# A change to a kernel

A Trainium2 kernel in raw Bass. Each change is traced through the code before it is run; then its result is given, and at the end why.

## The inputs

From the reference program:

~~~python
D_MODEL = 1024
BATCH = 1
SEQ = 512
DEPTH = 2
HEAD_DIM = 64
MLA_HEADS = 8
MLA_NOPE = 64
MLA_ROPE = 32
MLA_V = 64
MLA_Q_LORA = 384
MLA_KV_LORA = 256
ROPE_THETA = 10000.0
MOBA_HEADS = 8
MOBA_BLOCK = 256
MOBA_TOPK = 3
MOBA_QCHUNK = 32
SB_HEADS = 16
Q_BLOCK = 128
NUM_BUCKETS = 32
MAX_DISTANCE = 128
RMS_EPS = 1e-6
D_FF = -(-8 * D_MODEL // (3 * 256)) * 256
N_EVEN = (DEPTH + 1) // 2
N_ODD = DEPTH // 2
AB_IN = MLA_Q_LORA + MLA_KV_LORA + MLA_ROPE + 3 * MOBA_HEADS * HEAD_DIM
AB_OUT = MLA_HEADS * MLA_V + MOBA_HEADS * HEAD_DIM
SB_WIDTH = SB_HEADS * HEAD_DIM
kernel_name = 'hybrid_mla_moba_stickbreaking'
_drawn_inputs = setup_inputs
def setup_inputs(seed: int = 0) -> dict:
    key = jax.random.key(seed)
    ks = jax.random.split(key, 17)
    def nrm(k, shape, fan_in):
        return jax.random.normal(k, shape, jnp.float32) * (fan_in ** -0.5)
    def gain(k, shape):
        return 1.0 + 0.05 * jax.random.normal(k, shape, jnp.float32)
    return {
        'x': jax.random.normal(ks[0], (BATCH, SEQ, D_MODEL), jnp.float32),
        'mix_pre_g': gain(ks[1], (DEPTH, D_MODEL)),
        'mix_post_g': gain(ks[2], (DEPTH, D_MODEL)),
        'ffn_pre_g': gain(ks[3], (DEPTH, D_MODEL)),
        'ffn_post_g': gain(ks[4], (DEPTH, D_MODEL)),
        'ab_w_in': nrm(ks[5], (N_EVEN, D_MODEL, AB_IN), D_MODEL),
        'mla_q_norm_g': gain(ks[6], (N_EVEN, MLA_Q_LORA)),
        'mla_w_uq': nrm(ks[7], (N_EVEN, MLA_Q_LORA, MLA_HEADS * (MLA_NOPE + MLA_ROPE)), MLA_Q_LORA),
        'mla_kv_norm_g': gain(ks[8], (N_EVEN, MLA_KV_LORA)),
        'mla_w_ukv': nrm(ks[9], (N_EVEN, MLA_KV_LORA, MLA_HEADS * (MLA_NOPE + MLA_V)), MLA_KV_LORA),
        'ab_w_out': nrm(ks[10], (N_EVEN, AB_OUT, D_MODEL), AB_OUT),
        'rel_bias': 0.5 * jax.random.normal(ks[11], (NUM_BUCKETS, MOBA_HEADS), jnp.float32),
        'sb_w_qkv': nrm(ks[12], (N_ODD, D_MODEL, 3 * SB_WIDTH), D_MODEL),
        'sb_w_out': nrm(ks[13], (N_ODD, SB_WIDTH, D_MODEL), SB_WIDTH),
        'ffn_w_gate_up': nrm(ks[14], (DEPTH, D_MODEL, 2 * D_FF), D_MODEL),
        'ffn_w_down': nrm(ks[15], (DEPTH, D_FF, D_MODEL), D_FF),
    }
def setup_inputs(seed=0):
    import zlib
    import numpy as np
    out = dict(_drawn_inputs(seed))
    spreads = {}
    factors = {}
    for name, (base, spread) in spreads.items():
        noise = np.random.default_rng([zlib.crc32(name.encode()), seed]).standard_normal(out[name].shape)
        drawn = base * np.exp(spread * noise) if base else spread * noise
        out[name] = jnp.asarray(drawn.astype(out[name].dtype))
    for name, factor in factors.items():
        out[name] = (out[name] * factor).astype(out[name].dtype)
    return out
~~~

## The kernel

This version passes the check below. Parts that the changes do not touch are left out, as marked.

~~~python
import math
from contextlib import ExitStack
import numpy as np
import concourse.bass as bass
from concourse import mybir
F32 = mybir.dt.float32
F32R = mybir.dt.float32r
BF16 = mybir.dt.bfloat16
ALU = mybir.AluOpType
ACT = mybir.ActivationFunctionType
P = 128
T = 512
# ... lines 13 to 15 left out
FF = 2816
# ... lines 17 to 19 left out
HD = 64
# ... lines 21 to 23 left out
MLA_QH = HD + ROPE
MLA_SCALE = float(MLA_QH) ** -0.5
SCALE = float(HD) ** -0.5
# ... lines 27 to 32 left out
ROW_AT = {3: 0, 2: 512, 0: 896, 1: 1024}
COL_AT = {0: 0, 1: 512, 3: 896, 2: 1024}
# ... lines 35 to 86 left out
def bass_hybrid_two_layers(nc, x, mix_pre_g, mix_post_g, ffn_pre_g, ffn_post_g, ab_w_in,
# ... lines 88 to 95 left out
    order = {it[:3]: n for n, it in enumerate(items)}
    split_order = {}
    for it in items:
        if it[0] not in ("mv", "bv"):
            split_order[it[:3]] = len(split_order)
    inner_order = {}
    for it in items:
        if not it[5]:
            inner_order[it[:3]] = len(inner_order)
    def slots_of_step(hh):
        p, e = hh // 2, hh % 2
        if e:
            vt = groups[p + 1][-1] if p + 1 < len(groups) else None
            return [vt] + (groups[p + 2][0:2] if p + 2 < len(groups) else [None, None])
        if p + 1 >= len(groups):
            return [None] * 3
        g = groups[p + 1]
        return g[2:5] if len(g) == 6 else [g[2], None, None]
    ctx = ExitStack()
    with ctx:
        def sem(name):
            return ctx.enter_context(nc.semaphore(name))
        def sb(stack, name, shape, dt=F32):
            return stack.enter_context(nc.sbuf_tensor(name, shape, dt))
        hT = sb(ctx, "residual", [P, KD, T])
        with ExitStack() as s:
            h_tok = sb(s, "h_tokens", [P, KD, T])
        uh = sb(ctx, "u_hi", [P, KD, T], F32R)
        with ExitStack() as s:
            F = sb(s, "block_out", [P, KD, T])
        ul = sb(ctx, "u_lo", [P, KD, T], F32R)
        raw = sb(ctx, "w_raw", [P, NSLOT, 1024])
        wh = sb(ctx, "w_hi", [P, NSLOT, 1024], F32R)
        wl = sb(ctx, "w_lo", [P, NSLOT, 1024], F32R)
        ident = sb(ctx, "ident", [P, P])
        ones = sb(ctx, "ones", [P, P])
        tri_f = sb(ctx, "tri_f", [P, P])
        negtri = sb(ctx, "negtri", [P, P], F32R)
        negones = sb(ctx, "negones", [P, P], F32R)
        identb = sb(ctx, "identb", [P, P], BF16)
# ... lines 136 to 144 stand in the diff
        rinv = sb(ctx, "rinv", [P, TT])
        ssx = sb(ctx, "ssx", [P, TT])
        eps_t = sb(ctx, "eps", [P, 1])
        with ExitStack() as at0:
            vh = sb(at0, "v_hi", [P, 2, TT, 192], F32R)
            vl = sb(at0, "v_lo", [P, 2, TT, 192], F32R)
            oAh = sb(at0, "oA_hi", [P, 4, T], F32R)
            oAl = sb(at0, "oA_lo", [P, 4, T], F32R)
            logits = sb(at0, "logits", [P, 2, CW])
            pth = sb(at0, "probsT_hi", [P, CW], F32R)
            ptl = sb(at0, "probsT_lo", [P, CW], F32R)
            mx = sb(at0, "row_max", [P, 2, TT])
            nmx = sb(at0, "neg_max", [P, 2, TT])
            den = sb(at0, "den", [P, 2, TT])
            rden = sb(at0, "rden", [P, 2, TT])
            with ExitStack() as s:
                xt = sb(s, "x_tokens", [P, TT, D])
                junk = sb(s, "x_squares", [P, D])
                graw = sb(s, "gain_rows", [G_ROWS, P])
            with ExitStack() as s:
                sb(s, "below_x", [P, TT * D + D + P])
                hot = sb(s, "onehot", [NBUCKET + 1, 640])
                rb = sb(s, "rel_bias_rows", [NBUCKET + 1, 8])
            with ExitStack() as s:
                mq = [sb(s, f"mla_{n}", [P, 3, T], F32R) for n in ("q_hi", "q_lo", "k_hi", "k_lo")]
                cqh = sb(s, "cq_hi", [P, KQ, T], F32R)
                cql = sb(s, "cq_lo", [P, KQ, T], F32R)
                ckh = sb(s, "ckv_hi", [P, KKV, T], F32R)
                ckl = sb(s, "ckv_lo", [P, KKV, T], F32R)
                cs = sb(s, "cos_sin", [P, 2, T])
                cmask = sb(s, "causal", [P, T])
                r_q = sb(s, "r_q", [P, T])
                r_kv = sb(s, "r_kv", [P, T])
                rt = sb(s, "rope_tmp", [P, 2, T])
            with ExitStack() as s:
                oBh = sb(s, "oB_hi", [P, 4, T], F32R)
                oBl = sb(s, "oB_lo", [P, 4, T], F32R)
                bias = sb(s, "bias", [P, 2, T])
                sb(s, "below_moba_qk", [P, 2, T])
                bq = [sb(s, f"moba_{n}", [P, 2, T], F32R) for n in ("q_hi", "q_lo", "k_hi", "k_lo")]
        with ExitStack() as s:
            hidh = sb(s, "hidden_hi", [P, KF, T], F32R)
            hidl = sb(s, "hidden_lo", [P, KF, T], F32R)
            gs = sb(s, "gate", [P, 3, T])
            us = sb(s, "up", [P, 3, T])
        with ExitStack() as s:
# ... lines 191 to 197 stand in the diff
            wf = sb(s, "stick", [P, CW])
            swh = sb(s, "stick_hi", [P, 2, CW], F32R)
            swl = sb(s, "stick_lo", [P, 2, CW], F32R)
        ps = ctx.enter_context(nc.psum_tensor("banks", [P, 8, T], F32))
        brow = logits[0:8, 0, 0:640]
        def bank(b):
            return ps[:, b, :]
        def banks(b):
            return ps[:, b:b + 3, :].rearrange("p b n -> p (b n)")
        SC, PT, O_BANK, P_BANK = banks(0), banks(3), 6, 7
        ZB = [banks(0), banks(3)]
        oh = [oAh[:, n, :] for n in range(4)] + [oBh[:, n, :] for n in range(4)]
        ol = [oAl[:, n, :] for n in range(4)] + [oBl[:, n, :] for n in range(4)]
        raw_in = [sem(f"raw_in{n}") for n in range(NSLOT)]
        ukv_in = [sem(f"ukv_in{n}") for n in range(2)]
        w_hi, w_lo, w_used = sem("w_hi_done"), sem("w_lo_done"), sem("w_used")
        consts_ready = sem("consts_ready")
        tri_ready = sem("tri_ready")
        tri_r_ready = sem("tri_rounded")
        x_in = [sem(f"x_in{n}") for n in range(TT)]
        gains_in, tables_in, bias_in_sbuf = sem("gains_in"), sem("tables_in"), sem("bias_tables_in")
        gains_tr, gains_ready = sem("gains_transposed"), sem("gains_ready")
        x_tr, h_ready = sem("x_transposed"), sem("h_copied")
        uh_ready, u_ready = sem("u_hi_ready"), sem("u_ready")
        ssx_ready = sem("x_square_sums")
        sq_last = sem("last_squares")
        st_sum, st_rms, st_rinv = sem("stat_sums"), sem("stat_rms"), sem("stat_rinv")
        st_diag, st_bc, st_r = sem("stat_diag"), sem("stat_spread"), sem("stat_r_ready")
        sq_ready, sq_added = sem("squares_ready"), sem("squares_added")
        in_scaled = sem("latent_scaled")
        lat_hi, lat_ready = sem("latent_hi"), sem("latent_ready")
        brow_mm, brow_sb, brow_out = sem("bias_rows_mm"), sem("bias_rows_sbuf"), sem("bias_rows_dram")
        skew_out = sem("bias_copies_dram")
        bias_in = [sem(f"bias_in{n}") for n in range(2)]
        pj_mm, pj_read, pj_hi, pj_lo = sem("proj_product"), sem("proj_bank_read"), sem("proj_hi"), sem("proj_lo")
        rp_sw, rp_cos, rp_sin, rp_done = sem("rope_swapped"), sem("rope_cos"), sem("rope_sin"), sem("rope_done")
        kr_hi, kr_lo = sem("k_rope_hi"), sem("k_rope_lo")
        sc_done, sc_read, mx_neg = sem("scores_done"), sem("scores_read"), sem("max_negated")
        e_done, den_inv, p_done = sem("exp_done"), sem("den_inverted"), sem("probs_done")
        pt_done, pt_hi, pt_lo = sem("probsT_done"), sem("probsT_hi_done"), sem("probsT_lo_done")
        pv_done, o_hi, o_lo = sem("pv_done"), sem("o_hi_done"), sem("o_lo_done")
        f_read = sem("f_read")
        res_t, res_h = sem("branch_scaled"), sem("residual_added")
        gu_read = sem("gate_up_read")
        silu_done, act_mul = sem("silu_done"), sem("hidden_done")
        hid_hi, hid_lo = sem("hidden_hi_done"), sem("hidden_lo_done")
        v0_ready, v1_ready = sem("v_pad_ready"), sem("v1_pad_ready")
        qj_mm, qj_read, qj_hi, qj_lo = sem("sb_product"), sem("sb_bank_read"), sem("sb_hi"), sem("sb_lo")
        z_done, z_min, z_exp, z_ln = sem("z_done"), sem("z_clamped"), sem("z_exp"), sem("z_ln")
        ns_f, ns_hi, ns_lo = sem("softplus_ready"), sem("softplus_hi"), sem("softplus_lo")
        c_done, w_exp, sw_hi, sw_lo = sem("stick_sums"), sem("stick_exp"), sem("stick_hi"), sem("stick_lo")
        sv_done, so_hi_s, so_lo_s = sem("sb_pv_done"), sem("sb_o_hi"), sem("sb_o_lo")
        ht_mm, ht_even, ht_odd = sem("h_transposed"), sem("h_even_banks"), sem("h_odd_banks")
        gain_in, y_mm, y_ss, y_rms = sem("gain_rows_in"), sem("y_product"), sem("y_square_sums"), sem("y_rms")
        y_rinv, y_scaled = sem("y_rms_inverted"), sem("y_scaled")
        y_even, y_odd, y_out = sem("y_even_half"), sem("y_odd_half"), sem("y_out")
        EXP_SET, SQRT_SET, EXP_LN_SET, SILU_SET = 0, 3, 6, 18
        def load_functions(act, n):
            act.add_instruction(mybir.InstLoadActFuncSet(name=nc.get_next_instruction_name(), act_func_set_id=n,
                                                         engine=mybir.EngineType.Activation))
        def load(sp, c, src, kt, cols, stride=None):
            if c.c0 >= NSLOT:
                sp.wait_ge(w_lo, c.n - NSLOT + 1)
            stride = stride or cols
            dst = raw[:, c.slot, 0:kt * stride].rearrange("p (k n) -> p k n", k=kt)[:, :, 0:cols]
            sp.dma_start(dst, src.rearrange("(k p) n -> p k n", p=P)).then_inc(raw_in[c.slot], 16)
        def ukv(c):
            p, j = (c - CH_MLA) // 2, (c - CH_MLA) % 2
            return (ukv_in[p % 2], 48 * (p // 2 + 1)) if 0 <= p < MLA_PAIRS and j == 1 else None
        def width(c):
            if CH_MLA <= c < CH_MOBA:
                return (KQ * 2 * MLA_QH, KKV * 2 * P)[(c - CH_MLA) % 2]
            if CH_DN0 <= c < CH_DN0 + 3 * KD:
                return DN_PARTS[(c - CH_DN0) % 3][1] * P
            return KD * P
        def split_hi(act, c, also=None):
            if c.c0 >= CH_END:
                return
            if also:
                act.wait_ge(*also)
            act.wait_ge(raw_in[c.slot], 16 * (c.turn + 1))
            if c.c0 >= NSLOT:
                act.wait_ge(w_used, c.n - NSLOT + 1)
            w = width(c.c0)
            act.activation(wh[:, c.slot, 0:w], raw[:, c.slot, 0:w], ACT.Copy).then_inc(w_hi, 1)
        def split_lo(dve, c):
            if c.c0 >= CH_END:
                return
            dve.wait_ge(w_hi, c.n + 1)
            w = width(c.c0)
            dve.tensor_tensor(wl[:, c.slot, 0:w], raw[:, c.slot, 0:w], wh[:, c.slot, 0:w].bitcast(F32),
                              ALU.subtract).then_inc(w_lo, 1)
        def mm3(o, lh, ll, rh, rl, start, stop):
            nc.tensor.matmul(o, lh, rh, start=start, stop=False, skip_group_check=True)
            nc.tensor.matmul(o, lh, rl, start=False, stop=False, skip_group_check=True)
            return nc.tensor.matmul(o, ll, rh, start=False, stop=stop, skip_group_check=True)
        def project(pe, o, c, kt, stride, at, m, xh, xl, first=0, total=None, x_ready=None):
            total = total or kt
            for k in range(kt):
                if x_ready:
                    pe.wait_ge(x_ready[0], x_ready[1] + k + 1)
                s = slice(k * stride + at, k * stride + at + m)
                last = mm3(o, wh[:, c.slot, s], wl[:, c.slot, s], xh[:, first + k, :], xl[:, first + k, :],
                           start=(first + k == 0), stop=(first + k == total - 1))
            return last
        def stat_pe(pe, k, b, adds, last=None):
# ... lines 304 to 307 left out
            if last is not None:
                pe.wait_ge(sq_last, last)
                for t in range(TT):
                    mm = nc.tensor.matmul(bank(b)[:, t:t + 1], sqt[:, t * P:(t + 1) * P], ones[:, 0:1],
# ... lines 312 to 338 left out
        def square(act, src, n, k):
# ... lines 340 to 343 left out
            else:
                if AD0[k] + n > 1:
                    act.wait_ge(sq_added, AD0[k] + n - 1)
                act.activation(sqt[:, :], src, ACT.Square).then_inc(sq_ready, 1)
        def add_squares(pool, n, k):
# ... lines 349 to 351 left out
            nc.gpsimd.tensor_tensor(acc[:, :], acc[:, :], sqt[:, :], ALU.add).then_inc(sq_added, 1)
        def square_h(act, n, k):
# ... lines 354 to 356 left out
            else:
                if n > 2:
                    act.wait_ge(sq_added, AD0[k] + n - 2)
                dst = tf[:, n % 2, :]
            act.activation(dst, hT[:, n, :], ACT.Square).then_inc(sq_ready, 1)
        def add_h_squares(dve, n, k):
# ... lines 363 to 365 left out
            nc.vector.tensor_tensor(acc[:, :], acc[:, :], tf[:, n % 2, :], ALU.add).then_inc(sq_added, 1)
# ... lines 367 to 369 left out
        SQ0 = [sum(t for j, t in enumerate(tiles_of[:k]) if j not in posts) for k in range(10)]
        AD0 = [sum(t - (2 if j in posts else 1) for j, t in enumerate(tiles_of[:k]) if j) for k in range(11)]
        def f_pe(pe, chunks, fn, n, operands, f0, b):
            if not (f0 == 0 and n is not None and isinstance(n, int) and n < 2):
                pe.wait_ge(f_read, fn * KD + n - 1)
            at = 0
            total = sum(kt for _, kt in chunks)
            for c, kt in chunks:
                pe.wait_ge(w_lo, c.n + 1)
                for k in range(kt):
                    s = slice(k * P, (k + 1) * P)
                    xh, xl = operands(pe, at)
                    last = mm3(bank(b), wh[:, c.slot, s], wl[:, c.slot, s], xh, xl,
                               start=(at == 0), stop=(at == total - 1))
                    at += 1
                last.then_inc(w_used, 1)
        def f_act(act, last_chunk, b, n, first, k, final=False):
# ... lines 387 to 390 left out
            else:
                act.wait_ge(sq_added, AD0[k] + n - 1)
                sq = act.activation(sqt[:, :], bank(b), ACT.Square)
                if final:
                    sq.then_inc(sq_last, 1)
            act.activation(F[:, n, :] if isinstance(n, int) else F[:, bass.ds(n, 1), :], bank(b), ACT.Copy)\
                .then_inc(f_read, 1)
        def f_pool(pool, fn, n, k):
            pool.wait_ge(f_read, fn * KD + n + 1)
            if isinstance(n, int) and n == 1:
# ... lines 401 to 403 left out
            nc.gpsimd.tensor_tensor(acc[:, :], acc[:, :], sqt[:, :], ALU.add).then_inc(sq_added, 1)
# ... lines 405 to 408 left out
        def out_part(pe, ch, n, o_at, k0, k1):
# ... lines 410 to 412 left out
            for k in range(k0, k1):
                s = slice(k * P, (k + 1) * P)
                last = mm3(bank(OUT_BANK[n]), wh[:, c.slot, s], wl[:, c.slot, s], *o_at(k),
# ... lines 416 to 437 left out
        def res_dve(dve, r, k, g_post, g_pre, c):
            def lo(m):
                dve.wait_ge(uh_ready, KD * (r + 1) + m + 1)
                nc.vector.scalar_tensor_tensor(ul[:, m, :], hT[:, m, :], gains[:, g_pre + m:g_pre + m + 1],
                                               uh[:, m, :].bitcast(F32), ALU.mult, ALU.subtract).then_inc(u_ready, 1)
            stat_dve(dve, k, 0, None)
            for n in range(KD + 1):
                if n < KD:
# ... lines 446 to 450 left out
                    nc.vector.scalar_tensor_tensor(tf[:, n % 2, :], F[:, n, :], gains[:, g_post + n:g_post + n + 1],
                                                   r_post[:, :] if n else bank(0), ALU.mult, ALU.mult)\
                        .then_inc(res_t, 1)
                if n == 0:
                    dve.wait_ge(res_t, KD * r + 1)
                    nc.vector.tensor_tensor(hT[:, 0, :], hT[:, 0, :], tf[:, 0, :], ALU.add).then_inc(res_h, 1)
                    nc.vector.tensor_copy(r_post[:, :], bank(0)).then_inc(st_r, 1)
# ... lines 458 to 466 left out
        def res_act(act, r, k, g_pre, c):
            split_hi(act, Chunk(c + 2))
            for n in range(KD):
                act.wait_ge(res_h, KD * r + n + 1)
                act.activation(uh[:, n, :], hT[:, n, :], ACT.Copy, scale=gains[:, g_pre + n:g_pre + n + 1])\
# ... lines 472 to 477 left out
        def res_pool(pool, r):
            for n in range(1, KD):
                pool.wait_ge(res_t, KD * r + n + 1)
                nc.gpsimd.tensor_tensor(hT[:, n, :], hT[:, n, :], tf[:, n % 2, :], ALU.add).then_inc(res_h, 1)
        def two_products(pe, c, b0, b1, x_ready, r_copied):
# ... lines 483 to 486 left out
            for k in range(KD):
                pe.wait_ge(u_ready, x_ready + k + 1)
                s = slice(k * P, (k + 1) * P)
                for cc, b in ((c, b0), (c.later(1), b1)):
                    mm = mm3(bank(b), wh[:, cc.slot, s], wl[:, cc.slot, s], uh[:, k, :], ul[:, k, :],
# ... lines 492 to 496 left out
        def gu_sp(sp, ch, w):
            def tile(n0, i):
                c = gu_chunk(ch, n0, i)
                for half in range(2):
                    at = half * FF + n0 * P
                    src = w[:, at:at + P] if isinstance(i, int) and i == 0 else w[:, bass.ds(i * (3 * P) + at, P)]
# ... lines 503 to 507 left out
        def gu_pe(pe, ch, l, k):
            def tile(n0, i, halves=(0, 1)):
                c, b = gu_chunk(ch, n0, i), 2 * (n0 % 3)
                for half in halves:
                    cc = c.later(half)
                    pe.wait_ge(w_lo, cc.n + 1)
                    if n0 == 3 or not isinstance(i, int):
# ... lines 515 to 528 left out
        def gu_act(act, ch, l, k):
            def hi(n0, i):
                act.wait_ge(act_mul, KF * l + n0 + i * 3 + 1)
                o = hidh[:, n0, :] if isinstance(i, int) else hidh[:, bass.ds(i * 3 + n0, 1), :]
                act.activation(o, us[:, n0 % 3, :], ACT.Copy).then_inc(hid_hi, 1)
# ... lines 534 to 559 left out
        def gu_dve(dve, ch, l, k):
            def lo(n0, i):
                dve.wait_ge(hid_hi, KF * l + n0 + i * 3 + 1)
                o = hidl[:, n0, :] if isinstance(i, int) else hidl[:, bass.ds(i * 3 + n0, 1), :]
                h = hidh[:, n0, :] if isinstance(i, int) else hidh[:, bass.ds(i * 3 + n0, 1), :]
                nc.vector.tensor_tensor(o, us[:, n0 % 3, :], h.bitcast(F32), ALU.subtract).then_inc(hid_lo, 1)
# ... lines 566 to 584 left out
        def dn_chunks(ch, n0, i=0):
            return [(Chunk(ch + 3 * n0 + j, i, 6), kt) for j, (_, kt) in enumerate(DN_PARTS)]
        DN_TURNS = (KD - 2) // 2
        def dn_sp(sp, ch, w):
            def tile(n0, i):
                for (c, kt), (k0, _) in zip(dn_chunks(ch, n0, i), DN_PARTS):
                    rows = w[k0 * P:(k0 + kt) * P, :]
                    src = rows[:, n0 * P:(n0 + 1) * P] if isinstance(i, int) else rows[:, bass.ds(i * (2 * P) + n0 * P, P)]
# ... lines 593 to 598 left out
        def dn_pe(pe, ch, fn, l):
            def operands(ready):
                def at(pe, k):
# ... lines 602 to 604 left out
                return at
# ... lines 606 to 645 left out
        def last_sp(sp, w):
            sp.wait_ge(sq_added, AD0[N_FFN1 + 1])
            sp.dma_start(tf[:, :, :].rearrange("p a n -> p (a n)"), ffn_post_g[1:2, :].to_broadcast([P, D]))\
# ... lines 649 to 658 left out
        def last_pe(pe):
            for n, b in enumerate(BANK_ORDER):
# ... lines 661 to 667 left out
            def products(k, b):
                c, t, half = last_chunk(k), b // 2, b % 2
                tok, cols = slice(t * P, (t + 1) * P), slice(half * T, (half + 1) * T)
                return mm3(bank(b), hidh[:, k, tok], hidl[:, k, tok], wh[:, c.slot, cols], wl[:, c.slot, cols],
                           start=(k == 0), stop=(k == KF - 1))
            for k in range(KF - NSLOT):
                pe.wait_ge(w_lo, last_chunk(k).n + 1)
                pe.wait_ge(hid_lo, KF + k + 1)
                for n, b in enumerate(BANK_ORDER if k == 0 else range(8)):
# ... lines 677 to 691 left out
        def last_act(act):
            for n, b in enumerate(BANK_ORDER):
                if b % 2 == 0:
                    act.wait_ge(ht_mm, n + 1)
                    act.activation(h_tok[:, b, :], bank(b), ACT.Copy).then_inc(ht_even, 1)
# ... lines 697 to 705 left out
        def last_dve(dve):
            for n, b in enumerate(BANK_ORDER):
# ... lines 708 to 712 left out
            for t in range(TT):
# ... lines 714 to 716 left out
                nc.vector.scalar_tensor_tensor(two_banks(y_tok, t), two_banks(ps, t), rinv[:, t:t + 1],
                                               tf[:, :, :].rearrange("p a n -> p (a n)"), ALU.mult, ALU.mult)\
# ... lines 719 to 728 left out
        IN_TILES = [(0, P), (P, P), (2 * P, P), (O1, P), (O1 + P, P), (O2 - HD, MLA_QH)]
# ... lines 730 to 734 left out
        ROPE_ROWS = slice(HD, HD + ROPE)
# ... lines 736 to 754 left out
        tiles = [tf[:, 0, :], tf[:, 1, :], diag[:, :, :].rearrange("p t n -> p (t n)")]
# ... lines 756 to 767 left out
        def item_pe(pe, it):
# ... lines 769 to 786 left out
            elif kind == "mk":
                mm = project(pe, b[0:HD, :], c, KKV, P, e * HD, HD, ckh, ckl)
# ... lines 789 to 797 left out
        for n, it in enumerate(items):
# ... lines 799 to 802 left out
        for it in items:
# ... lines 804 to 809 left out
        def v_views(v, buf):
            return v[:, buf, :, 0:HD], v[:, buf, :, 2 * HD:3 * HD]
        def qk_dst(it):
            kind, p, e = it[:3]
            if kind[0] == "m":
                j = 0 if kind == "mq" else 2
                rows = slice(0, MLA_QH) if kind == "mq" else slice(0, HD)
                return [mq[j + a][rows, head_of(it) % 3, :] for a in range(2)], rows
            j = 0 if kind == "bq" else 2
            return [bq[j + a][:, p % 2, :] for a in range(2)], slice(0, P)
# ... lines 820 to 835 left out
        def item_act(act, it):
# ... lines 837 to 842 left out
            if kind == "vt":
                item_done(act, it)
                if p == 0:
                    act.wait_ge(v0_ready, 1)
                src = bank(item_bank(it)).rearrange("p (t h n) -> p t h n", t=TT, h=2)
                a, b = v_views(vh, p % 2)
                act.activation(a, src[:, :, 0, :], ACT.Copy)
                act.activation(b, src[:, :, 1, :], ACT.Copy).then_inc(pj_hi, 1)
                return
            (hi, _), rows = qk_dst(it)
# ... lines 853 to 856 left out
            act.activation(hi, scaled_tile(it)[rows, :], ACT.Copy).then_inc(pj_hi, 1)
        def item_scale(dve, it, swap=True):
# ... lines 859 to 863 left out
            if kind[0] == "m":
                rows = slice(0, {"mq": MLA_QH, "mk": HD, "mv": P}[kind])
                r = r_q if kind == "mq" else r_kv
                scale = MLA_SCALE if kind == "mq" else 1.0
            else:
                rows, r, scale = slice(0, P), r_pre, SCALE if kind == "bq" else 1.0
# ... lines 870 to 875 left out
            nc.vector.scalar_tensor_tensor(scaled_tile(it)[rows, :], bank(item_bank(it))[rows, :], scale, r[rows, :],
# ... lines 877 to 882 left out
        def item_lo(dve, it):
# ... lines 884 to 889 left out
            if kind == "vt":
                src = bank(item_bank(it)).rearrange("p (t h n) -> p t h n", t=TT, h=2)
                for x in range(2):
                    ins = nc.vector.tensor_tensor(v_views(vl, p % 2)[x], src[:, :, x, :],
                                                  v_views(vh, p % 2)[x].bitcast(F32), ALU.subtract)
                ins.then_inc(pj_read, 1)
                return
            (hi, lo), rows = qk_dst(it)
            nc.vector.tensor_tensor(lo, scaled_tile(it)[rows, :], hi.bitcast(F32), ALU.subtract).then_inc(pj_lo, 1)
# ... lines 899 to 902 left out
        for it in items:
            if it[0] in ("mq", "mk", "bq", "bk"):
                lo_order[it[:3]] = len(lo_order)
        def scores_pe(pe, hh):
# ... lines 907 to 913 left out
            if p < MLA_PAIRS:
                rows, b, (qh, ql, kh, kl) = slice(0, MLA_QH), hh % 3, mq
            else:
                rows, b, (qh, ql, kh, kl) = slice(HD * e, HD * e + HD), p % 2, bq
            for i in (3, 1, 2, 0):
                w, at, q = P * (i + 1), ROW_AT[i], slice(i * P, (i + 1) * P)
                mm = mm3(SC[:, at:at + w], qh[rows, b, q], ql[rows, b, q], kh[rows, b, 0:w], kl[rows, b, 0:w],
# ... lines 921 to 923 left out
        def scores_dve(dve, hh):
# ... lines 925 to 927 left out
            if hh < 2 * MLA_PAIRS:
                add = cmask[:, :]
                if hh == 0:
                    dve.wait_ge(v0_ready, 2)
# ... lines 932 to 936 left out
            for x, i in enumerate((3, 1, 2, 0)):
                w, at = P * (i + 1), ROW_AT[i]
                if x < 3:
                    dve.wait_ge(sc_done, 3 * hh + x + 1)
                ins = nc.vector.tensor_tensor_reduce(logits[:, b, at:at + w], SC[:, at:at + w], add[:, T - w:T], 1.0,
                                                     -3.0e38, ALU.add, ALU.max, mx[:, b, i:i + 1])
            ins.then_inc(sc_read, 1)
            dve.wait_ge(sc_read, hh + 1)
            nc.vector.tensor_scalar(nmx[:, b, :], mx[:, b, :], -1.0, None, ALU.mult).then_inc(mx_neg, 1)
        def exp_act(act, hh):
            b = hh % 2
            act.wait_ge(mx_neg, hh + 1)
            for i in (3, 1, 2, 0):
                w, at = P * (i + 1), ROW_AT[i]
                ins = act.activation(logits[:, b, at:at + w], logits[:, b, at:at + w], ACT.Exp,
                                     bias=nmx[:, b, i:i + 1], accum_out=den[:, b, i:i + 1])
            ins.then_inc(e_done, 1)
# ... lines 954 to 956 left out
        def norm_act(act, hh):
            b = hh % 2
            act.wait_ge(den_inv, hh + 1)
            for i in (3, 1, 2, 0):
                w, at = P * (i + 1), ROW_AT[i]
                ins = act.activation(logits[:, b, at:at + w], logits[:, b, at:at + w], ACT.Copy,
                                     scale=rden[:, b, i:i + 1])
            ins.then_inc(p_done, 1)
# ... lines 965 to 975 left out
        def probs_act(act, hh):
# ... lines 977 to 979 left out
            act.activation(pth[:, :], PT[:, 0:CW], ACT.Copy).then_inc(pt_hi, 1)
        def probs_dve(dve, hh):
            dve.wait_ge(pt_hi, hh + 1)
            nc.vector.tensor_tensor(ptl[:, :], PT[:, 0:CW], pth[:, :].bitcast(F32), ALU.subtract)\
                .then_inc(pt_lo, 1)
        def values(out_bank, v, buf, e, xh, xl, at0):
            for j in range(TT):
                w, at, cols = T - P * j, COL_AT[j] + at0, slice(HD * e, HD * e + P)
                mm = mm3(out_bank[:, P * j:T], v[0][:, buf, j, cols], v[1][:, buf, j, cols],
                         xh[:, at:at + w], xl[:, at:at + w], start=(e == 0 and j == 0), stop=(e == 1 and j == TT - 1))
# ... lines 990 to 1000 left out
        def o_act(act, p):
            act.wait_ge(pv_done, 2 * p + 2)
            act.activation(oh[p], bank(O_BANK), ACT.Copy).then_inc(o_hi, 1)
        def o_dve(dve, p):
            dve.wait_ge(o_hi, p + 1)
            nc.vector.tensor_tensor(ol[p], bank(O_BANK), oh[p].bitcast(F32), ALU.subtract).then_inc(o_lo, 1)
        def sb_bank(p, j):
            return {(0, 0): 6, (0, 1): 7, (0, 2): 5, (1, 0): 4, (1, 1): 3}.get((p, j), P_BANK) \
                if isinstance(p, int) else P_BANK
        def sb_item_pe(pe, p, par, j):
            if sb_bank(p, j) == P_BANK:
                pe.wait_ge(qj_read, p * 4 + j)
            if j < 3:
                c = sb_chunk(p, j)
                pe.wait_ge(w_lo, c.n + 1)
                project(pe, bank(sb_bank(p, j)), c, KD, P, 0, P, uh, ul).then_inc(w_used, 1)
            else:
                tb = tf_sb(par, 2)
                for t in range(TT):
                    mm = nc.tensor.transpose(bank(P_BANK)[:, t * P:(t + 1) * P], tf[:, tb, t * P:(t + 1) * P],
                                             ident[:, :])
                mm.then_inc(qj_mm, 1)
        def tf_sb(par, j):
            return (par * 3 + j) % 2
        def sb_chunk(p, j):
            c = Chunk(CH_SB + j)
            c.turn, c.n = c.turn + p, c.n + p * 3
            return c
        def sb_later(p, j, k):
            c = Chunk(CH_SB + j + k)
            c.turn, c.n = c.turn + p, c.n + p * 3
            return c
        def sb_split_act(act, p, j):
            split_hi(act, sb_later(p, j, AHEAD))
        def sb_split_dve(dve, p, j):
            split_lo(dve, sb_later(p, j, AHEAD))
        def sb_item_act(act, p, par, j):
            if j == 3:
                act.wait_ge(qj_mm, p + 1)
                if not isinstance(p, int) or p >= 2:
                    act.wait_ge(sv_done, 2 * p - 2)
                elif p == 0:
                    act.wait_ge(v1_ready, 1)
                src = bank(P_BANK).rearrange("p (t h n) -> p t h n", t=TT, h=2)
                a, b = v_views(sv[0], par)
                act.activation(a, src[:, :, 0, :], ACT.Copy)
                act.activation(b, src[:, :, 1, :], ACT.Copy).then_inc(qj_hi, 1)
                return
# ... lines 1049 to 1055 stand in the diff
                dve.wait_ge(qj_mm, p)
            b = sb_bank(p, j)
            nc.vector.scalar_tensor_tensor(tf[:, tf_sb(par, j), :], bank(b), -SCALE if j == 0 else 1.0,
                                           r_pre[:, :], ALU.mult, ALU.mult).then_inc(qj_read, 1)
# ... lines 1060 to 1067 stand in the diff
            for x in range(2):
                ins = nc.vector.tensor_tensor(v_views(sv[1], par)[x], src[:, :, x, :],
                                              v_views(sv[0], par)[x].bitcast(F32), ALU.subtract)
            ins.then_inc(qj_read, 1)
        def z_pe(pe, p, par, e, first=False):
            hh = p * 2 + e
# ... lines 1074 to 1086 stand in the diff
                                      skip_group_check=True)
            mm.then_inc(z_done, 1)
        def z_act_exp(act, p, e):
            hh = p * 2 + e
            act.wait_ge(z_done, hh + 1)
            if not (isinstance(p, int) and hh == 0):
                act.wait_ge(ns_lo, hh)
            act.activation(lsp[:, :], ZB[e][:, 0:CW], ACT.Exp, scale=-1.0).then_inc(z_exp, 1)
        def z_dve_clamp(dve, p, e):
            dve.wait_ge(z_exp, p * 2 + e + 1)
            nc.vector.tensor_scalar(lsp[:, :], lsp[:, :], 1e17, None, ALU.min).then_inc(z_min, 1)
        def z_act_ln(act, p, e):
            act.wait_ge(z_min, p * 2 + e + 1)
            act.activation(lsp[:, :], lsp[:, :], ACT.Ln, bias=1.0).then_inc(z_ln, 1)
        def z_dve(dve, p, e):
            hh = p * 2 + e
            dve.wait_ge(z_ln, hh + 1)
            nc.vector.scalar_tensor_tensor(lsp[:, :], lsp[:, :], -1.0, ZB[e][:, 0:CW], ALU.mult, ALU.min)\
                .then_inc(ns_f, 1)
        def ns_dve_hi(dve, p, e, first=False):
            hh = p * 2 + e
            dve.wait_ge(ns_f, hh + 1)
            if not first:
                dve.wait_ge(c_done, hh)
            nc.vector.tensor_copy(nsh[:, :], lsp[:, :]).then_inc(ns_hi, 1)
        def ns_dve_lo(dve, p, e):
            dve.wait_ge(ns_hi, p * 2 + e + 1)
            nc.vector.tensor_tensor(nsl[:, :], lsp[:, :], nsh[:, :].bitcast(F32), ALU.subtract).then_inc(ns_lo, 1)
        def c_pe(pe, p, e):
            hh = p * 2 + e
            pe.wait_ge(ns_lo, hh + 1)
            Z = ZB[e]
            for j in range(TT):
                for jj in range(j, TT):
                    at, w = COL_AT[j] + (jj - j) * P, T - P * jj
                    lt = negtri if jj == j else negones
                    for n in (nsh, nsl):
                        mm = nc.tensor.matmul(Z[:, at:at + w], lt[:, :], n[:, COL_AT[jj]:COL_AT[jj] + w],
                                              start=False, stop=False, skip_group_check=True)
# ... lines 1126 to 1138 left out
        def w_pool(pool, p, e):
            pool.wait_ge(sw_hi, p * 2 + e + 1)
            nc.gpsimd.tensor_tensor(swl[:, e, :], wf[:, :], swh[:, e, :].bitcast(F32), ALU.subtract)\
                .then_inc(sw_lo, 1)
        def sb_pv_pe(pe, p, par, e):
            hh = p * 2 + e
            pe.wait_ge(sw_lo, hh + 1)
            if e == 0:
                pe.wait_ge(qj_read, p * 4 + 4)
                if not (isinstance(p, int) and p == 0):
                    pe.wait_ge(so_lo_s, p)
            values(bank(O_BANK), sv, par, e, swh[:, e, :], swl[:, e, :], 0).then_inc(sv_done, 1)
        def sb_o_act(act, p):
            act.wait_ge(sv_done, p * 2 + 2)
            o = soh[:, p, :] if isinstance(p, int) else soh[:, bass.ds(p, 1), :]
            act.activation(o, bank(O_BANK), ACT.Copy).then_inc(so_hi_s, 1)
        def sb_o_dve(dve, p):
            dve.wait_ge(so_hi_s, p + 1)
            h = soh[:, p, :] if isinstance(p, int) else soh[:, bass.ds(p, 1), :]
            o = sol[:, p, :] if isinstance(p, int) else sol[:, bass.ds(p, 1), :]
            nc.vector.tensor_tensor(o, bank(O_BANK), h.bitcast(F32), ALU.subtract).then_inc(so_lo_s, 1)
        def out1_at(k):
            return soh[:, k, :], sol[:, k, :]
        def sb_pair_pe(pe, p, par, first=False, last=False):
            q = 1 - par
# ... lines 1164 to 1167 left out
            z_pe(pe, p, par, 1)
# ... lines 1169 to 1188 left out
            sb_pv_pe(pe, p, par, 0)
            if last:
                out_part(pe, CH_OUT1, 2, out1_at, 0, 4)
        def sb_pair_act(act, p, par, first=False, last=False):
            q = 1 - par
# ... lines 1194 to 1213 left out
        def sb_pair_dve(dve, p, par, first=False, last=False):
            q = 1 - par
# ... lines 1216 to 1247 left out
        block = ctx.enter_context(nc.Block())
        @block.sync
        def _(sp):
            def load_in(n):
                at, cols = IN_TILES[n]
                load(sp, Chunk(CH_IN + n), ab_w_in[0][:, at:at + cols], KD, cols, P)
# ... lines 1254 to 1267 left out
            for p in range(MLA_PAIRS):
# ... lines 1269 to 1271 left out
                for kv in range(2):
                    for h in range(2):
                        at = (2 * p + h) * 2 * HD + kv * HD
                        dst = raw[:, c.slot, kv * KKV * P:(kv + 1) * KKV * P].rearrange("p (k h n) -> p k h n", k=KKV, h=2)
                        sp.dma_start(dst[:, :, h, :], mla_w_ukv[0][:, at:at + HD].rearrange("(k p) n -> p k n", p=P))\
# ... lines 1277 to 1297 left out
        def _(pool):
# ... lines 1299 to 1309 left out
            for v in (vh, vl):
                nc.gpsimd.memset(v[:, :, :, HD:2 * HD].bitcast(F32), 0.0)
            pool.wait_ge(h_ready, KD)
            pool.wait_ge(ssx_ready, TT)
            pool.wait_ge(brow_mm, 1)
            nc.gpsimd.memset(cmask[:, :], 0.0).then_inc(v0_ready, 1)
            pool.wait_ge(v0_ready, 1)
            nc.gpsimd.affine_select(out=cmask[:, :], in_=cmask[:, :], compare_op=ALU.is_ge, fill=NEG, base=T - P,
                                    pattern=[[-1, T]], channel_multiplier=1).then_inc(v0_ready, 1)
            for n in (1, 2):
                add_squares(pool, n, N_CQ)
            add_squares(pool, 1, N_CKV)
            pool.wait_ge(tables_in, 16)
            pool.wait_ge(sq_added, AD0[N_CKV + 1])
            rope_rows_pool(pool, tf[:, 1, :], 0, (in_scaled, 6))
            for it in items[0:8]:
                item_pool(pool, it)
            def load_bias(m):
                if m == 0:
                    pool.wait_ge(skew_out, 16)
                if m >= 2:
                    pool.wait_ge(sc_read, 2 * MLA_PAIRS + m - 1)
                else:
                    pool.wait_ge(sc_done, 3 * 2 * MLA_PAIRS)
                skewed = bass.AP(tensor=bias_t, offset=640 * P * m + P - 1, ap=[[640 - 1, P], [1, T]])
                pool.dma_start(bias[:, m % 2, :], skewed)\
                    .then_inc(bias_in[m % 2], 16)
            for hh in range(NH0):
                for it in slots_of_step(hh):
                    item_pool(pool, it)
                if hh == 2 * MLA_PAIRS - 3:
                    load_bias(0)
                    load_bias(1)
                elif 2 * MLA_PAIRS - 3 < hh < NH0 - 4:
                    load_bias(hh - 2 * MLA_PAIRS + 4)
            pool.wait_ge(rp_done, 2 * MLA_PAIRS + 1)
            f_adds(pool, 0, N_POST_A0)
            res_pool(pool, 0)
            gu_pool(pool, 0)
# ... lines 1349 to 1355 stand in the diff
                w_pool(pool, p, 1)
            sb_turns(pool, pair)
            f_adds(pool, 2, N_POST_A1)
            res_pool(pool, 2)
            gu_pool(pool, 1)
            last_pool(pool)
        @block.scalar
        def _(act):
            for g, r0, n in ((mix_pre_g, G_MIX_PRE, 16), (mix_post_g, G_MIX_POST, 16), (ffn_pre_g, G_FFN_PRE, 16),
                             (ffn_post_g, G_FFN_POST, 16), (mla_q_norm_g, G_Q, KQ), (mla_kv_norm_g, G_KV, KKV)):
                act.dma_start(graw[r0:r0 + n, :], g.rearrange("l (k p) -> (l k) p", p=P)).then_inc(gains_in, 16)
            split_hi(act, Chunk(0))
            act.wait_ge(gains_ready, 1)
            for k in range(KD):
                act.wait_ge(h_ready, k + 1)
                act.activation(uh[:, k, :], hT[:, k, :], ACT.Copy, scale=gains[:, k:k + 1]).then_inc(uh_ready, 1)
                if k in (1, KD - 1):
                    split_hi(act, Chunk(1 if k == 1 else 2))
            for t in range(TT):
                act.wait_ge(x_in[t], 16)
                if t:
                    act.wait_ge(ssx_ready, t)
                act.activation(junk[:, :], xt[:, t, :], ACT.Square, accum_out=ssx[:, t:t + 1]).then_inc(ssx_ready, 1)
                if t == 1:
                    split_hi(act, Chunk(3))
            act.wait_ge(consts_ready, 2)
            act.activation(negtri[:, :], tri_f[:, :], ACT.Copy, scale=-1.0)
            act.activation(negones[:, :], ones[:, :], ACT.Copy, scale=-1.0)
            act.activation(identb[:, :], ident[:, :], ACT.Copy)
            act.activation(big[:, :], tri_f[:, :], ACT.Copy, scale=-NEG).then_inc(tri_r_ready, 1)
            stat_act(act, N_X, None, D)
            split_hi(act, Chunk(4))
            split_hi(act, Chunk(5))
            for n in range(len(IN_TILES)):
                if n > 3:
                    split_hi(act, Chunk(CH_IN + n + AHEAD), ukv(CH_IN + n + AHEAD))
                if n == len(IN_TILES) - 1:
                    break
                hi, _, m = lat_dst[n]
                k, first = lat_norm[n]
# ... lines 1396 to 1400 left out
                act.activation(hi[:, m, :], tf[:, n % 2, :], ACT.Copy,
                               scale=gains[:, lat_gain[n]:lat_gain[n] + 1]).then_inc(lat_hi, 1)
                square(act, tf[:, n % 2, :], first, k)
# ... lines 1404 to 1407 left out
            for b in range(3):
                ins = act.activation(mq[2][ROPE_ROWS, b, :], tf[ROPE_ROWS, 1, :], ACT.Copy)
            ins.then_inc(kr_hi, 1)
            load_functions(act, EXP_SET)
            for n, it in enumerate(items[0:6]):
# ... lines 1413 to 1469 left out
        def _(dve):
# ... lines 1471 to 1476 left out
            for k in range(KD + 1):
# ... lines 1478 to 1480 left out
                if k:
                    m = k - 1
                    dve.wait_ge(uh_ready, m + 1)
                    nc.vector.scalar_tensor_tensor(ul[:, m, :], hT[:, m, :], gains[:, m:m + 1],
                                                   uh[:, m, :].bitcast(F32), ALU.mult, ALU.subtract)\
# ... lines 1486 to 1497 left out
            for n in range(len(IN_TILES)):
# ... lines 1499 to 1503 left out
                rows = slice(0, P) if n < 5 else ROPE_ROWS
# ... lines 1505 to 1508 left out
                nc.vector.tensor_tensor(tf[rows, n % 2, :], bank(n)[rows, :], r_pre[rows, :], ALU.mult)\
                    .then_inc(in_scaled, 1)
                if n < 5:
# ... lines 1512 to 1515 left out
                    nc.vector.scalar_tensor_tensor(lo[:, m, :], tf[:, n % 2, :],
                                                   gains[:, lat_gain[n]:lat_gain[n] + 1],
                                                   hi[:, m, :].bitcast(F32), ALU.mult, ALU.subtract)\
                        .then_inc(lat_ready, 1)
            dve.wait_ge(tables_in, 16)
            rope_rows_dve(dve, tf[:, 1, :], 0, (in_scaled, 6))
# ... lines 1522 to 1529 left out
            for b in range(3):
                ins = nc.vector.tensor_tensor(mq[3][ROPE_ROWS, b, :], tf[ROPE_ROWS, 1, :],
                                              mq[2][ROPE_ROWS, b, :].bitcast(F32), ALU.subtract)
            ins.then_inc(kr_lo, 1)
# ... lines 1534 to 1590 left out
            dve.wait_ge(qj_lo, 1)
# ... lines 1592 to 1703 left out
def kernel(**inputs):
# ... lines 1705 to 1714 left out
    for i, (shape, dtype) in enumerate(_OUTS):
# ... lines 1716 to 1721 left out
~~~

## The check

Each version is built for the chip and then run in the instruction-level simulator with its race detector on. The run must end, and the outputs must be finite and agree with the reference within bounds. A version can fail by a data race, a semaphore race, a deadlock, NaN or inf, wrong values, a read of memory that it has not written, or a refusal by the build. The simulator fills memory that was never written with NaN and refuses most reads of bytes that still belong to an earlier tile.

## Change 1, to the kernel above

~~~diff
--- before.py
+++ after.py
@@ -136,9 +136,9 @@
         big = sb(ctx, "big", [P, P], BF16)
         gains = sb(ctx, "gains", [P, G_ROWS])
         r_pre = sb(ctx, "r_pre", [P, T])
-        r_post = sb(ctx, "r_post", [P, T])
         acc = sb(ctx, "sq_sum", [P, T])
         sqt = sb(ctx, "sq_tile", [P, T])
+        r_post = sqt
         diag = sb(ctx, "diag", [P, TT, P])
         tf = sb(ctx, "tf", [P, 2, T])
         rms = sb(ctx, "rms", [P, TT])
@@ -191,7 +191,8 @@
             sv = [sb(s, f"sb_{n}", [P, 2, TT, 192], F32R) for n in ("v_hi", "v_lo")]
             soh = sb(s, "so_hi", [P, KD, T], F32R)
             sol = sb(s, "so_lo", [P, KD, T], F32R)
-            sq = [sb(s, f"sb_{n}", [P, 2, T], F32R) for n in ("q_hi", "q_lo", "k_hi", "k_lo")]
+            sq = [sb(s, f"sb_{n}", [P, 2, 2, T], F32R) for n in ("q_hi", "q_lo")] \
+                + [sb(s, f"sb_{n}", [P, 2, T], F32R) for n in ("k_hi", "k_lo")]
             lsp = sb(s, "softplus", [P, CW])
             nsh = sb(s, "nsp_hi", [P, CW], F32R)
             nsl = sb(s, "nsp_lo", [P, CW], F32R)
@@ -1049,7 +1050,15 @@
             act.wait_ge(qj_read, p * 4 + j + 1)
             if not isinstance(p, int) or p >= 2:
                 act.wait_ge(z_done, 2 * p - 2)
-            act.activation(sq[2 * j][:, par, :], tf[:, tf_sb(par, j), :], ACT.Copy).then_inc(qj_hi, 1)
+            if j == 0:
+                if isinstance(p, int) and p == 0:
+                    act.wait_ge(v1_ready, 1)
+                for e in range(2):
+                    r = slice(HD * e, HD * e + HD)
+                    ins = act.activation(sq[0][r, par, e, :], tf[r, tf_sb(par, j), :], ACT.Copy)
+                ins.then_inc(qj_hi, 1)
+                return
+            act.activation(sq[2][:, par, :], tf[:, tf_sb(par, j), :], ACT.Copy).then_inc(qj_hi, 1)
         def sb_scale(dve, p, par, j):
             dve.wait_ge(w_used, sb_chunk(p, j).n + 1)
             if not (isinstance(p, int) and p == 0):
@@ -1060,8 +1069,15 @@
         def sb_item_dve(dve, p, par, j):
             if j < 2:
                 dve.wait_ge(qj_hi, p * 3 + j + 1)
-                nc.vector.tensor_tensor(sq[2 * j + 1][:, par, :], tf[:, tf_sb(par, j), :],
-                                        sq[2 * j][:, par, :].bitcast(F32), ALU.subtract).then_inc(qj_lo, 1)
+                if j == 0:
+                    for e in range(2):
+                        r = slice(HD * e, HD * e + HD)
+                        ins = nc.vector.tensor_tensor(sq[1][r, par, e, :], tf[r, tf_sb(par, j), :],
+                                                      sq[0][r, par, e, :].bitcast(F32), ALU.subtract)
+                    ins.then_inc(qj_lo, 1)
+                    return
+                nc.vector.tensor_tensor(sq[3][:, par, :], tf[:, tf_sb(par, j), :],
+                                        sq[2][:, par, :].bitcast(F32), ALU.subtract).then_inc(qj_lo, 1)
                 return
             dve.wait_ge(qj_hi, p * 3 + 3)
             src = bank(P_BANK).rearrange("p (t h n) -> p t h n", t=TT, h=2)
@@ -1074,13 +1090,12 @@
             pe.wait_ge(qj_lo, p * 2 + 2)
             if not (isinstance(p, int) and hh < 2):
                 pe.wait_ge(w_exp, hh - 1)
-            rows = slice(HD * e, HD * e + HD)
             Z = ZB[e]
             for j in (0, 1, 3, 2):
                 w, at = T - P * j, COL_AT[j]
                 k = slice(j * P, (j + 1) * P)
-                mm3(Z[:, at:at + w], sq[2][rows, par, k], sq[3][rows, par, k],
-                    sq[0][rows, par, P * j:T], sq[1][rows, par, P * j:T], start=(j != 3), stop=False)
+                mm3(Z[:, at:at + w], sq[2][:, par, k], sq[3][:, par, k],
+                    sq[0][:, par, e, P * j:T], sq[1][:, par, e, P * j:T], start=(j != 3), stop=False)
             for j in range(TT):
                 at = COL_AT[j]
                 mm = nc.tensor.matmul(Z[:, at:at + P], identb[:, :], big[:, :], start=False, stop=False,
@@ -1349,7 +1364,10 @@
             f_adds(pool, 1, N_POST_F0)
             res_pool(pool, 1)
             for v in sv:
-                ins = nc.gpsimd.memset(v[:, :, :, HD:2 * HD].bitcast(F32), 0.0)
+                nc.gpsimd.memset(v[:, :, :, HD:2 * HD].bitcast(F32), 0.0)
+            for q in sq[0:2]:
+                for e in range(2):
+                    ins = nc.gpsimd.memset(q[HD * (1 - e):HD * (1 - e) + HD, :, e, :].bitcast(F32), 0.0)
             ins.then_inc(v1_ready, 1)
             def pair(pool, p, par, first=False, last=False):
                 w_pool(pool, p, 0)
~~~

### Trace

**Step 1. The hunks.**
- H1: `r_post` loses its buffer and becomes another name for `sqt`, [128, 512] fp32, freeing 2 KiB.
- H2: `sq[0]`, `sq[1]` grow to [P, 2, 2, T] F32R; `sq[2]`, `sq[3]` stay [P, 2, T]; later tensors of the scope move up.
- H3: `sb_item_act`, j=0, writes `sq[0][r, par, e, :]` in two halves, with a new wait `v1_ready >= 1` at p=0; j=1 writes `sq[2]`.
- H4: `sb_item_dve`, j=0, writes `sq[1]` in two halves; j=1 writes `sq[3]`.
- H5: `z_pe` contracts over 128 partitions into `ZB[e]`, reading `sq[0..1][:, par, e, ...]`.
- H6: Pool adds four memsets on `sq[0:2]`; the `v1_ready` increment moves to the last.

**Step 2. H1, who writes and reads `r_post`.** In `res_dve`, trip n=0 reads `bank(0)`, then `tensor_copy(r_post[:, :], bank(0)).then_inc(st_r, 1)` writes it. Trips n=1..7 read it as in1. `sqt` is written by ACT in `square` and `f_act`, read by Pool in `add_squares` and `f_pool`, and read by PE in `stat_pe` (`sqt[:, t * P:(t + 1) * P]` after `sq_last`). Three questions follow.

**Step 3. Do earlier accesses of `sqt` end before the DVE copy?** The last ACT write of a block is the final square, `sq.then_inc(sq_last, 1)`. PE waits `pe.wait_ge(sq_last, last)` and reads `sqt`. `res_dve` opens with `stat_dve(dve, k, 0, None)`, and its n=0 operand in `bank(0)` is the spread statistic, which depends on those PE sums through `st_sum`, `st_rms`, `st_diag` and `st_bc`. The bodies of those waits are left out. The data dependence itself is fixed: bank 0 holds nothing valid until the sums that read `sqt` have finished, and the sums also need `acc`, hence Pool's last read of `sqt`. The copy further follows `dve.wait_ge(res_t, KD * r + 1)`, which for r=0 is 1, the completion of the n=0 read of bank 0. The copy therefore lands after all those accesses.

**Step 4. Is `sqt` overwritten while `r_post` is live?** During the residual, ACT squares `hT` for the next norm in `square_h`. Its printed branch uses `dst = tf[:, n % 2, :]`, and `add_h_squares` reads `tf`. The other branch, lines 354 to 356, is left out. The analogous structure of `square` and `f_act`, with `sq_added` waits starting one trip later and `AD0` subtracting 1 add for a non-post norm, means exactly one tile of eight is not added; the printed add targets `acc`. No printed line of `square_h` names `sqt`. The next printed write of `sqt` is `f_act` of the following block, whose bank depends, through earlier products, on those over `ul`. `project` waits `u_ready`, and `lo(m)` waits `uh_ready >= KD*(r+1)+m+1`, 16 for r=0, m=7. That needs `res_h >= 8`, which Pool raises after `pool.wait_ge(res_t, 8)`, the increment on the n=7 read of `r_post`. So that later write follows the last read; r=1 and r=2 give `res_t` 16 and 24 alike.

**Step 5. The same-engine read of `r_post` at n=1.** The Trainium skill, "VectorE: DVE Perf Modes", warns that a same-engine read-after-write needs a semaphore. The copy increments `st_r`; the waits before the n=1 read are in lines 446 to 450, left out. The alias alters neither instruction nor their order.

**Step 6. Space.** Each q tensor goes from 4096 to 8192 bytes per partition: +8192, less 2048 from H1. In KiB, the outer tensors are hT 16, uh 16, ul 16, raw/wh/wl 36 (three chunks per pair with `turn + p` gives NSLOT 3), constants 2.5, gains at most about 0.3 (69 rows), r_pre, acc, sqt, diag 2 each, tf 4: about 99. CW is 1024+256 = 1280, 5 KiB. The scope holds sv 12, soh and sol 32, sq 24, lsp/nsh/nsl 15, wf 5, swh/swl 20: 108. Total about 207 KiB. The FFN scope is 88+12 = 100. In bytes: 49152 + 36864 + 2560 + 276 + 8192 + 4096 = 101140, plus rms, rinv, ssx, eps 52, gives 101192; the scope adds 110592, total 211784. The Trainium skill, "SBUF — State Buffer", gives about 208 KiB usable, about 212,800 bytes, leaving about 1,000 bytes before padding. Without H1 the sum would be 213832, over the limit. Eight small tensors padded by under 64 bytes each still fit. G_ROWS itself is left out; even 128 rows adds only 236.

**Step 7. Who writes `sq[0..1]` before PE reads all 128 partitions?** For e=0, ACT and DVE write rows 0:64 and the memset zeroes rows 64:128; for e=1 the reverse; the memset covers both `par`. Every byte read is written under the name. Starts 0 and 64 are quadrant starts. In H4 both SBUF inputs use the same `r`, so they start in one quadrant. The F32 bitcast memset writes 0.0 into SBUF, which Pool can reach.

**Step 8. Ordering of the zeros.** Pool increments `v1_ready` to 1 on the last memset. ACT at p=0, j=0 waits for it, writes, and raises `qj_hi` to 1; DVE waits `qj_hi >= 1`, raises `qj_lo`; `z_pe` waits `qj_lo >= 2`. For later p the chain passes through the same ACT stream. The Trainium skill, "GPSIMD Engine Reference", states that each core works through its queue and an instruction completes when all eight cores are done, but warns of cross-core reads. The last memset covers partitions 0:64 only; idle cores still signal, after their earlier shares, and no memset reads anything. The memset regions are disjoint from each other and from the ACT writes. The wait is under `isinstance(p, int) and p == 0`, the same peeled case as the existing j=3 wait.

**Step 9. Old owners of those bytes.** `sq` starts at scope offset 44 KiB and ends at 68 KiB, over `hidl` (44 to 88 KiB). The memsets follow `f_adds(pool, 1, ...)` and `res_pool(pool, 1)`, whose `res_t >= 16` needs the FFN0 statistic, hence all down products reading `hidl`. The later tensors now reach 108 KiB, over `gs`/`us` and beyond, all finished by then.

**Step 10. Deadlock and counts.** `v1_ready` depends on `res_t` and on Pool's earlier waits, which precede ACT's p=0 item; no cycle. `qj_hi` and `qj_lo` still rise once per item, on the second half; ACT and DVE queues are strict FIFO. For p=2, `z_done >= 2` guards rewriting par 0; for p=7, 12.

**Step 11. Values.** For e=0 the other head's k rows meet zero q rows; they are finite, written by the full-width `sq[2]`, `sq[3]` writes. Shapes: lhsT [128,128], rhs [128, w] with w = 512, 384, 128, 256. Outputs, banks and start flags are unchanged, so Z is equal.

**Step 12. Weighing.** No printed line shows a fault. The space margin is about 1 KiB; the unseen first branch of `square_h` remains. The riskiest new access is the DVE copy into `sqt`, closed behind `dve.wait_ge(res_t, KD * r + 1)` and ahead by `pool.wait_ge(res_t, KD * r + n + 1)`. The version is expected to pass.

Verdict before the run: it passes the check (chance of passing: 77 in 100).

### Result

The version failed with a data race.

~~~text
RaceCondition: Serialization hazard (Pool instruction with Q7 core 4 writing SBUF partitions 64-79 then Pool instruction with Q7 core 0 writing SBUF partitions 64-79): the earlier instruction is Pool instruction #102 and engine Pool is only synchronized with Pool instructions through #98 when the current instruction issues; two Q7 cores both reading, or both writing, the same 16 SBUF partitions at the same time can corrupt data and hang the Pool engine (seen on trn2 hardware). Make the Pool engine wait for the earlier instruction's completion before it issues the current one.
Earlier instruction:
I-667 :  PL Memset out=[dt.float32@sb_v_lo_set+64:[[1536, 128], [192, 8], [1, 64]]] mode=Const constant=0 
Current instruction:
I-668 :  PL Memset out=[dt.float32@sb_q_hi_set+131072:[[2048, 64], [1024, 2], [1, 512]]] mode=Const constant=0 
~~~

## Trying a fix

The earlier instruction is the second pass of the memset over `sv`, on `sb_v_lo`, all 128 partitions from 0, so Q7 core 4 writes 64-79. The current one is the first new memset, `sb_q_hi` at e=0. Its slice `HD * (1 - e)` starts at partition 64; the cores are counted from that start, so core 0 writes 64-79. Pool is synchronized only through #98, so #102 may still be running on core 4. Disjoint tensors do not help, and step 8 missed this. The fault is the start at 64; `sb_q_lo` at e=0 repeats it. A repair must supply a wait or the same core split. Memsets from partition 0 over whole q tensors give the split; ACT and DVE then overwrite the live halves, already ordered behind `v1_ready`.

~~~diff
--- before.py
+++ after.py
@@ -1367,6 +1367,5 @@
                 nc.gpsimd.memset(v[:, :, :, HD:2 * HD].bitcast(F32), 0.0)
             for q in sq[0:2]:
-                for e in range(2):
-                    ins = nc.gpsimd.memset(q[HD * (1 - e):HD * (1 - e) + HD, :, e, :].bitcast(F32), 0.0)
+                ins = nc.gpsimd.memset(q[:, :, :, :].bitcast(F32), 0.0)
             ins.then_inc(v1_ready, 1)
             def pair(pool, p, par, first=False, last=False):
~~~

Core 4 now owns partitions 64-79 in the `sv` memsets, both q memsets and `w_pool`, so the reported pair cannot recur. The new risk is that the zeros also cover the halves that ACT and DVE write. ACT waits for `v1_ready` on the last memset before its first q write, and DVE follows through `qj_hi`. No count or space changes. A fault hidden behind this one, most likely around the `r_post` alias in left-out lines, remains possible. Chance of passing: 86 in 100.

The patched version passed the check.

The run confirms that with every new memset starting at partition 0 the kernel passes; it was not run on a chip. This cures the fault: the cores now match. "A repair must supply a wait or the same core split" is too strict: zeroing on another engine, still ordered before the reads of q, would also remove this hazard. Zeroing only the idle halves is given up.

## Why change 1 failed

The rule comes from the message: two Q7 cores must not both write, or both read, the same 16 partitions at once, whichever bytes they touch. Pool's program order does not supply the ordering, since each core moves on after its own share. Before the change the back-to-back `sv` memsets needed no wait: both start at partition 0, so every partition kept its core.

Corruption and a hang of the Pool engine have been seen on trn2.

The trace in hindsight. Step 8 went wrong. It closed on "no memset reads anything" and "The memset regions are disjoint from each other". It compared bytes and never asked whether a memset starting at partition 64 uses the same cores as a full-width one. It never paired the first q memset with its Pool neighbour, the `sv[1]` memset.

The printed code showed the opening: the change puts a memset that starts at partition 64 right behind that neighbour, which starts at partition 0, with no `pool.wait_ge` between them. The page that step 8 cites already warns that consecutive Pool instructions are no barrier between cores.

Step 6 miscounted the constants. Five 512-byte tensors plus `identb` and `big` at 256 make 3072, not 2560. With its other figures the total is 212296, the margin about 500 bytes, and 214344 without H1. The build accepted it.

Step 4 says that `project` waits `u_ready`; as printed, `project` waits only on an `x_ready` passed to it, and a `u_ready` wait stands in `two_products`. Step 12 wrongly held that no printed line shows a fault and called the copy into `sqt` the riskiest access. The patched version keeps `r_post = sqt` and passes.

To carry over. When a change adds or moves a Pool compute instruction, or removes a Pool wait, compare the start partitions of operands that are both read, or both written, on overlapping partitions by that instruction and an earlier or later Pool one. Where the starts give the same 16 partitions to different cores, check that some Pool wait or explicit drain orders the later instruction after the earlier one's completion. Disjoint bytes and write-only access do not close the question.
